# A change to a kernel

A Trainium2 kernel in raw Bass. Each change is traced through the code before it is run; then its result is given, and at the end why.

## The inputs

From the reference program:

~~~python
D_MODEL = 1024
BATCH = 1
SEQ = 1024
DEPTH = 2
DEC_BATCH = 8
DEC_SEQ = 16
PAST_LEN = 256
CHUNK = 64
META = 16
N_HEADS = 16
HEAD_DIM = 64
N_KV_A = 2
WINDOW = 128
WIN_CHUNKS = WINDOW // CHUNK
N_KV_B = 1
N_IDX_HEADS = 8
IDX_DIM = 64
TOPK_MAX = 256
Q_BLOCK = 128
D_FF = 2816
CONV_W = 3
NUM_BUCKETS = 32
MAX_DISTANCE = 128
EPS = 1e-6
N_A = (DEPTH + 1) // 2
N_B = DEPTH // 2
QKV_A = (N_HEADS + 2 * N_KV_A) * HEAD_DIM
QKV_B = (N_HEADS + 2 * N_KV_B) * HEAD_DIM
IN_B = QKV_B + N_IDX_HEADS * IDX_DIM + IDX_DIM + N_IDX_HEADS
SPLIT_B = (N_HEADS * HEAD_DIM, (N_HEADS + N_KV_B) * HEAD_DIM, QKV_B,
           QKV_B + N_IDX_HEADS * IDX_DIM, QKV_B + N_IDX_HEADS * IDX_DIM + IDX_DIM)
kernel_name = "hybrid_swa_sink_dsa_convffn_stream_step"
_drawn_inputs = setup_inputs
def setup_inputs(seed: int = 0) -> dict:
    key = jax.random.key(seed)
    ks = jax.random.split(key, 32)
    f32 = jnp.float32
    nbuf = min(WINDOW, PAST_LEN)
    def nrm(k, shape, scale=1.0):
        return jax.random.normal(k, shape, f32) * scale
    return {
        "x_prompt": nrm(ks[0], (BATCH, SEQ, D_MODEL)),
        "x_sample": nrm(ks[1], (DEC_BATCH, DEC_SEQ, D_MODEL)),
        "cache_meta_k_a": nrm(ks[2], (N_A, DEC_BATCH, META, N_KV_A, HEAD_DIM)),
        "cache_meta_v_a": nrm(ks[3], (N_A, DEC_BATCH, META, N_KV_A, HEAD_DIM)),
        "cache_win_k_a": nrm(ks[4], (N_A, DEC_BATCH, nbuf, N_KV_A, HEAD_DIM)),
        "cache_win_v_a": nrm(ks[5], (N_A, DEC_BATCH, nbuf, N_KV_A, HEAD_DIM)),
        "cache_meta_k_b": nrm(ks[6], (N_B, DEC_BATCH, META, N_KV_B, HEAD_DIM)),
        "cache_meta_v_b": nrm(ks[7], (N_B, DEC_BATCH, META, N_KV_B, HEAD_DIM)),
        "cache_k_b": nrm(ks[8], (N_B, DEC_BATCH, PAST_LEN, N_KV_B, HEAD_DIM)),
        "cache_v_b": nrm(ks[9], (N_B, DEC_BATCH, PAST_LEN, N_KV_B, HEAD_DIM)),
        "cache_kidx_b": nrm(ks[10], (N_B, DEC_BATCH, PAST_LEN, IDX_DIM)),
        "state_conv": nrm(ks[11], (DEPTH, DEC_BATCH, CONV_W - 1, D_FF)),
        "meta_tokens": nrm(ks[12], (META, D_MODEL)),
        "rpe_table": nrm(ks[13], (NUM_BUCKETS, N_HEADS), 0.5),
        "g_attn": 1.0 + nrm(ks[14], (DEPTH, D_MODEL), 0.01),
        "g_ffn": 1.0 + nrm(ks[15], (DEPTH, D_MODEL), 0.01),
        "g_final": 1.0 + nrm(ks[16], (D_MODEL,), 0.01),
        "w_qkv_a": nrm(ks[17], (N_A, D_MODEL, QKV_A), D_MODEL ** -0.5),
        "sinks_a": nrm(ks[18], (N_A, N_HEADS), 0.5),
        "w_o_a": nrm(ks[19], (N_A, N_HEADS * HEAD_DIM, D_MODEL), (N_HEADS * HEAD_DIM) ** -0.5),
        "w_in_b": nrm(ks[20], (N_B, D_MODEL, IN_B), D_MODEL ** -0.5),
        "w_o_b": nrm(ks[21], (N_B, N_HEADS * HEAD_DIM, D_MODEL), (N_HEADS * HEAD_DIM) ** -0.5),
        "w_gate": nrm(ks[22], (DEPTH, D_MODEL, D_FF), D_MODEL ** -0.5),
        "w_up": nrm(ks[23], (DEPTH, D_MODEL, D_FF), D_MODEL ** -0.5),
        "conv_w": nrm(ks[24], (DEPTH, CONV_W, D_FF), CONV_W ** -0.5),
        "conv_b": nrm(ks[25], (DEPTH, D_FF), 0.01),
        "w_down": nrm(ks[26], (DEPTH, D_FF, D_MODEL), D_FF ** -0.5),
    }
def setup_inputs(seed=0):
    import zlib
    import numpy as np
    out = dict(_drawn_inputs(seed))
    spreads = {}
    factors = {'g_attn': 2.943, 'g_ffn': 2.876, 'g_final': 5.714, 'sinks_a': 7.798, 'conv_b': 3.336}
    for name, (base, spread) in spreads.items():
        noise = np.random.default_rng([zlib.crc32(name.encode()), seed]).standard_normal(out[name].shape)
        drawn = base * np.exp(spread * noise) if base else spread * noise
        out[name] = __import__('jax').numpy.asarray(drawn.astype(out[name].dtype))
    for name, factor in factors.items():
        out[name] = (out[name] * factor).astype(out[name].dtype)
    return out
~~~

## The kernel

This version passes the check below. Parts that the changes do not touch are left out, as marked.

~~~python
from contextlib import ExitStack
import numpy as np
import concourse.bass as bass
from concourse import mybir
F32 = mybir.dt.float32
F32R = mybir.dt.float32r
I32 = mybir.dt.int32
I16 = mybir.dt.int16
U16 = mybir.dt.uint16
BF16 = mybir.dt.bfloat16
ALU = mybir.AluOpType
ACT = mybir.ActivationFunctionType
# ... lines 13 to 15 left out
META = 16
# ... lines 17 to 27 left out
D_FF = 2816
# ... lines 29 to 33 left out
KT = D_MODEL // P
FT = D_FF // P
# ... lines 36 to 76 left out
def build(nc, a, out):
    with ExitStack() as ctx:
# ... lines 79 to 106 left out
        gT = sb("gains", [P, KT, 5])
        convT = sb("conv_consts", [P, 2, FT, 20])
        eps = sb("eps", [P, 1])
        cs = sb("conv_ctx", [P, FT, 18])
# ... lines 111 to 152 left out
        XH, XL = x12["xh"], x12["xl"]
# ... lines 154 to 164 left out
        x4 = region(
            4 * (3 * T + 1024) + 96,
            [("ga", [P, GA], F32), ("ac", [P, GA], F32), ("gb", [P, T], F32)],
            [("sq0", [P, T], F32), ("sq1", [P, T], F32), ("acc", [P, T], F32)],
# ... lines 169 to 198 left out
        mm_done = sem("gemm_done")
        evac = [sem("gemm_out0"), sem("gemm_out1")]
        xh_done = sem("x_hi_done")
        xl_done = sem("x_lo_done")
        sq_done = sem("square_done")
        acc_done = sem("squares_added")
# ... lines 205 to 209 left out
        stores = sem("stores")
        chunks = []
        def w_cols(w, c0, n):
            return w[:, c0:c0 + n].rearrange("(k p) n -> p k n", p=P)
# ... lines 214 to 221 left out
        for kind, c0, n in proj_a:
            chunks.append(w_cols(QKV_A_W, c0, n))
        C_WOA = len(chunks)
        for m in range(KT):
            chunks.append(w_cols(a["w_o_a"][0], m * P, P))
        C_FFA = len(chunks)
        C_PB = C_FFA + 3 * FT
        C_WOB = C_PB + len(proj_b)
        C_FFB = C_WOB + KT
        chunk_src = dict(enumerate(chunks))
        for i, (kind, c0, n) in enumerate(proj_b):
            chunk_src[C_PB + i] = w_cols(W_B, c0, n)
        for m in range(KT):
            chunk_src[C_WOB + m] = w_cols(a["w_o_b"][0], m * P, P)
        J_PA = 0
        J_WOA = J_PA + len(proj_a)
        J_FFA = J_WOA + KT
        J_PB = J_FFA + 12 * (FT // 2)
        J_WOB = J_PB + len(proj_b)
        J_FFB = J_WOB + KT
        J_FIN = J_FFB + 12 * (FT // 2)
        def last_job(c):
            def after_norm(base, i):
                return base + i
            if c < C_WOA:
                return after_norm(J_PA, c)
            if c < C_FFA:
                return J_WOA + c - C_WOA
            if c < C_PB:
                return ffn_job(J_FFA, c - C_FFA)
            if c < C_WOB:
                return after_norm(J_PB, c - C_PB)
            if c < C_FFB:
                return J_WOB + c - C_WOB
            return ffn_job(J_FFB, c - C_FFB)
        def ffn_job(base, i):
# ... lines 258 to 260 left out
            jb = base + 4 + 12 * it
            if it == FT // 2 - 1:
                return jb + 7
            return jb + (0, 8, 8, 9, 10, 11)[k]
# ... lines 265 to 320 left out
        PLAN_A, G_END_A = plan(UA, G_ATT_A)
# ... lines 322 to 344 left out
        G_CTX_A = G_END_A
        G_KI = G_CTX_A + 6
# ... lines 347 to 350 left out
        PLAN_B, G_END_B = plan(UB, G_ATT_B)
        G_CTX_B = G_END_B
        G_FIN = G_CTX_B + 6
        NU_B = len(UB)
        NS_B = 2 * (DEC_BATCH + 1)
        parked = sem("residual_parked")
# ... lines 357 to 382 left out
        back = [sem(f"residual_back{i}") for i in range(KT)]
# ... lines 384 to 413 left out
        NORM_G = (0, 2, 1, 3, 4)
# ... lines 415 to 457 left out
        def pre_take_a(eng, copy, g, b, n, is_dve=False):
# ... lines 459 to 470 left out
        def residual(dve, j, m, i=None):
            wait_at(dve, mm_done, j + 1, 12, i)
            dve.tensor_tensor(c3(h[:, m, :]), c3(h[:, m, :]), pse(j), ALU.add).then_inc(evac[j % 2], 1)
        def ffn_act(act, copy, l, j0):
            def tile(F, u, i, jd):
# ... lines 476 to 479 left out
                if jd is not None:
                    wait_at(act, mm_done, jd, 12, i)
                copy(x3["gu_hi"][:, u, :], x4["gb"][:]).then_inc(guh_done, 1)
            F0 = l * FT
            for u in range(2):
                tile(F0 + u, u, None, j0)
            with act.Fori(0, FT // 2 - 1) as i:
                for u in range(2):
                    tile(F0 + 2 + u, u, i, j0 + 4 + 9)
        def ffn_dve(dve, l, j0):
            F0 = l * FT
# ... lines 491 to 494 left out
            def gate(F, u, j, i):
# ... lines 496 to 500 left out
                wait_at(dve, mm_done, j + 1, 12, i)
                src = ps[j % 2]
                dve.tensor_tensor(ga[:, 2:2 + 2 * CH].rearrange("p (c n) -> p c n", c=2), src[:, 0:2, 0:CH],
                                  R[:, 0:2 * CH].rearrange("p (c n) -> p c n", c=2), ALU.mult)
                dve.tensor_tensor(ga[:, 2 + 2 * CH:2 + MAIN], src[:, 2, 0:MAIN - 2 * CH], Rm, ALU.mult)
                dve.tensor_tensor(gs[:, :, 2:], src[:, 2, MAIN - 2 * CH:MAIN - 2 * CH + SAMPLE]
                                  .rearrange("p (b t) -> p b t", b=DEC_BATCH), Rs, ALU.mult).then_inc(evac[j % 2], 1)
                wait_at(dve, cc_done, 2 * F + 1, 4, i)
                dve.tensor_copy(gs[:, :, 0:2], cc[:, 0:16].rearrange("p (b w) -> p b w", b=DEC_BATCH)).then_inc(cc_done, 1)
                wait_at(dve, evac[j % 2], j // 2 + 1, 6, i)
# ... lines 511 to 514 left out
                dve.tensor_scalar(ac, ga[:, 0:GA - 2], cc[:, 16:17], cc[:, 19:20], ALU.mult, ALU.add).then_inc(conv_step, 1)
                for w in (1, 2):
                    wait_at(dve, conv_step, 3 * F + w, 6, i)
                    dve.scalar_tensor_tensor(ac, ga[:, w:w + GA - 2], cc[:, 16 + w:17 + w], ac, ALU.mult, ALU.add).then_inc(conv_step, 1)
            def up(F, u, j, i):
                wait_at(dve, gul_done, F, 2, i)
                wait_at(dve, mm_done, j + 1, 12, i)
                dve.tensor_tensor(c3(gb[:]), pse(j), c3(R[:]), ALU.mult).then_inc(evac[j % 2], 1)
                wait_at(dve, evac[j % 2], j // 2 + 1, 6, i)
                wait_at(dve, gel_done, F + 1, 2, i)
                ac = x4["ac"]
                dve.tensor_tensor(gb[:, 0:MAIN], gb[:, 0:MAIN], ac[:, 0:MAIN], ALU.mult)
                acs = ac[:, 2 + MAIN:GA].rearrange("p (b w) -> p b w", b=DEC_BATCH)[:, :, 0:DEC_SEQ]
                gv = gb[:, MAIN:MAIN + SAMPLE].rearrange("p (b t) -> p b t", b=DEC_BATCH)
                dve.tensor_tensor(gv, gv, acs, ALU.mult).then_inc(prod_done, 1)
                wait_at(dve, guh_done, F + 1, 2, i)
                dve.tensor_tensor(x3["gu_lo"][:, u, :], gb[:], x3["gu_hi"][:, u, :].bitcast(F32),
                                  ALU.subtract).then_inc(gul_done, 1)
            dve.memset(ga[:, 0:2], 0.0).then_inc(pad_ga, 1)
            dve.wait_ge(pad_ga, l + 1)
            gate(F0, 0, j0, None)
            up(F0, 0, j0 + 1, None)
            gate(F0 + 1, 1, j0 + 2, None)
            up(F0 + 1, 1, j0 + 3, None)
            jb = j0 + 4
            with dve.Fori(0, FT // 2 - 1) as i:
                gate(F0 + 2, 0, jb, i)
                for m in range(KT):
                    residual(dve, jb + 1 + m, m, i)
# ... lines 544 to 551 stand in the diff
                if g % 2 != who:
                    continue
                n = min(4, FT - 4 * gi) * P
                eng.wait_ge(pe_tr, g + 1)
                copy(x3["ctx_rows"][:, 4 * gi * P:4 * gi * P + n], tb[g % 2][0:18, 0:n]).then_inc(tr_out[g % 2], 1)
# ... lines 557 to 609 left out
        def pre_take_b(eng, copy, g, b, n, is_dve=False):
# ... lines 611 to 618 left out
        def _(sp):
# ... lines 620 to 627 left out
            def load_ffn(l, c0):
# ... lines 629 to 632 left out
                for c, w, f in ((0, gate, 0), (1, up, 0), (2, gate, 1), (3, up, 1)):
                    one(c0 + c, w_cols(w, f * P, P), c0 + c - 1)
                with sp.Fori(0, FT // 2 - 1) as i:
# ... lines 636 to 638 left out
                    for k, src in enumerate(srcs):
# ... lines 640 to 643 left out
                        one(c0 + 4 + k, src, c0 + 4 + k - 1 + 6 * i)
                for k in range(2):
                    one(c0 + 64 + k, a["w_down"][l][(FT - 2 + k) * P:(FT - 1 + k) * P, :]
                        .rearrange("p (m n) -> p m n", m=KT), c0 + 63 + k)
# ... lines 648 to 681 left out
            for c in range(3, C_WOA):
# ... lines 683 to 686 left out
            sp.wait_ge(evac[j % 2], j // 2 + 1)
            sp.dma_start(x4["kt0"][64:128, :], x4["kt0"][0:64, :]).then_inc(kdup, 16)
            sp.dma_start(x4["kt1"][0:64, :], x4["kt1"][64:128, :]).then_inc(kdup, 16)
            for c in range(C_WOA, C_WOA + 3):
# ... lines 691 to 693 left out
            for g in range(KV_A):
                for p in range(2):
                    for h2 in range(4):
                        hd = 8 * g + 2 * h2 + p
                        r = slice(64 * p + 16 * h2, 64 * p + 16 * h2 + 16)
                        for c0, n, o in ((16, 16, 127 + 128), (32, 128, 127)):
                            sp.dma_start(x4["sbias_a"][r, g, c0:c0 + n], bass.AP(
                                tensor=bias_dram.tensor, offset=hd * S + o, ap=[[FLEN - 1, 16], [1, n]])).then_inc(sb_in, 16)
            sp.wait_ge(mm_done, J_WOA)
# ... lines 703 to 732 left out
            for b in range(DEC_BATCH):
                r = slice(DEC_SEQ * b, DEC_SEQ * (b + 1))
                sp.dma_start(wk[b, keep:, :], x12["ktok"][r, 1, :]).then_inc(stores, 16)
                sp.dma_start(wv[b, keep:, :], rreg["vsam"][r, :]).then_inc(stores, 16)
            sp.dma_start(wk[:, 0:keep, :], ck[:, DEC_SEQ:, :]).then_inc(stores, 16)
            sp.dma_start(wv[:, 0:keep, :], cv[:, DEC_SEQ:, :]).then_inc(stores, 16)
            sp.dma_start(out[2][0, 0].rearrange("w g d -> w (g d)"), x12["ktok"][:, 0, :]).then_inc(stores, 16)
            sp.dma_start(out[3][0, 0].rearrange("w g d -> w (g d)"), x12["vtok"][:, QT - 1, :]).then_inc(stores, 16)
            sp.dma_start(out[4][0, 0].rearrange("w g d -> w (g d)"), x12["ktok"][0:META, 2, :]).then_inc(stores, 16)
            sp.dma_start(out[5][0, 0].rearrange("w g d -> w (g d)"), x12["vmeta"][:]).then_inc(stores, 16)
            sp.wait_ge(stores, 16 * 22)
            for c in range(C_WOA + 3, C_FFA):
                load_w(c)
            load_ffn(0, C_FFA)
            for c in range(C_PB, C_PB + 3):
                load_w(c)
            store_ctx(0, G_CTX_A)
            for par in range(2):
                sp.wait_ge(evac[par], (J_PB - par + 1) // 2)
# ... lines 752 to 756 left out
            sp.wait_ge(mm_done, J_PB)
# ... lines 758 to 769 left out
            sp.wait_ge(evac[J_PB % 2], J_PB // 2 + 1)
            sp.dma_start(x4["kit2"][64:128, :], x4["kit"][0:64, :]).then_inc(ki_dup, 16)
            for par in range(2):
                g = G_KI + par
# ... lines 774 to 776 left out
            sp.dma_start(out[8][0, 0].rearrange("(a p) d -> p a d", p=P), kitok[:, 0:8, 0:HD]).then_inc(stores, 16)
            sp.dma_start(out[16][0].rearrange("b t d -> (b t) d"), kitok[:, 8, 0:HD]).then_inc(stores, 16)
# ... lines 779 to 791 left out
            for p in range(2):
                for h2 in range(8):
                    for c0, n, o in ((16, 16, 127 + 128), (160, 128, 127)):
                        sp.dma_start(x4["sbias_b"][16 * h2:16 * h2 + 16, p, c0:c0 + n], bass.AP(
# ... lines 796 to 803 left out
            for kv, (ip, im, isam) in enumerate(((6, 9, 14), (7, 10, 15))):
                d = slice(HD * kv, HD * (kv + 1))
                sp.dma_start(out[ip][0, 0, :, 0].rearrange("(a p) d -> p a d", p=P), kvtok[:, 0:8, d]).then_inc(stores, 16)
                sp.dma_start(out[im][0, 0, :, 0], kvtok[0:META, 9, d]).then_inc(stores, 16)
                sp.dma_start(out[isam][0, :, :, 0].rearrange("b t d -> (b t) d"), kvtok[:, 8, d]).then_inc(stores, 16)
# ... lines 809 to 823 left out
            sp.wait_ge(stores, 16 * 30)
            for b in range(3):
                load_stream(b)
            for c in range(C_PB + 12, C_WOB + 3):
# ... lines 828 to 830 left out
            sp.wait_ge(mm_done, J_WOB)
# ... lines 832 to 835 left out
            for c in range(C_WOB + 3, C_FFB):
                if c == C_WOB + 5:
                    sp.wait_ge(s_pv, NU_A + NU_B)
                    for m in range(KT):
                        sp.dma_start(h[:, m, :], park_dram[:, m * T:(m + 1) * T]).then_inc(back[m], 16)
                load_w(c)
            load_ffn(1, C_FFB)
            sp.wait_ge(mm_done, J_FIN - KT)
            gf = a["g_final"]
            sp.dma_start(x12["gfin"][:], bass.AP(tensor=gf.tensor, offset=0, ap=[[0, P], [1, D_MODEL]])).then_inc(gf_in, 16)
            store_ctx(1, G_CTX_B)
            for tt in range(9):
# ... lines 848 to 850 left out
                sp.dma_start(dst, x12["yt"][:, tt, :]).then_inc(stores, 16)
            sp.wait_ge(stores, 16 * (22 + 8 + 9))
            sp.wait_ge(ctx_out, 64)
        @block.gpsimd
        def _(pool):
            def split(c, n=P, waits=None):
                pool.wait_ge(w_raw[c % 2], 16 * (c // 2 + 1))
                if c >= 3:
                    pool.wait_ge(mm_done, last_job(c - 3) + 1)
                pool.tensor_copy(whi[c % 3][:, :, 0:n], raw[c % 2][:, :, 0:n]).then_inc(w_hi_done, 1)
                pool.wait_ge(w_hi_done, c + 1)
                pool.tensor_tensor(wlo[c % 3][:, :, 0:n], raw[c % 2][:, :, 0:n],
# ... lines 863 to 878 stand in the diff
                        job = last_job(c - 3)
                        assert last_job(c + 3) - job == 12
                        pool.wait_ge(w_raw[c % 2], 16 * (c // 2 + 1) + 48 * i)
                        pool.nop(nofuse=True)
                        pool.wait_ge(mm_done, job + 1 + 12 * i)
# ... lines 884 to 887 left out
                        pool.tensor_tensor(wlo[c % 3][:], raw[c % 2][:], whi[c % 3][:].bitcast(F32),
                                           ALU.subtract).then_inc(w_split, 1)
                for c in range(c0 + 64, c0 + 66):
                    split(c)
            def stage_rows(b, base, n):
                pool.wait_ge(mm_done, J_WOB if base else J_WOA)
                for par in range(2):
                    pool.wait_ge(evac[par], ((J_WOB if base else J_WOA) - par + 1) // 2)
# ... lines 896 to 899 left out
                if base:
                    pool.wait_ge(w_split, C_WOB + 3)
                else:
                    pool.wait_ge(w_split, C_WOA + 3)
# ... lines 904 to 920 left out
            for c in range(C_WOA):
                split(c)
                if c == 0:
                    add_squares(0)
            for c in range(C_WOA, C_WOA + 3):
                split(c)
            pool.wait_ge(s_srow, 2)
            pool.wait_ge(s_zero, 2)
            for n, u in enumerate(UA):
# ... lines 930 to 932 left out
                pool.wait_ge(pe_tr, UA[n - 3]["t_end"]) if n >= 3 else pool.wait_ge(mm_done, J_WOA)
                src = sinkn[:, u["h"]:u["h"] + 1] if u["kind"] == "prompt" else srow[:, u["g"], 2:3]
                pool.tensor_copy(x12["xa"][:, n % 3, 0:1], src).then_inc(s_sink, 1)
                if u["kind"] == "prompt":
# ... lines 937 to 944 stand in the diff
                pool.wait_ge(evac[j % 2], j // 2 + 1)
# ... lines 946 to 952 stand in the diff
                    scale_rows(i - 2)
            for i in range(len(proj_b) - 2, len(proj_b)):
                split(C_WOB + i - len(proj_b) + 2)
                scale_rows(i)
            split(C_WOB + 2)
# ... lines 958 to 964 left out
            for n in range(NS_B, NU_B):
# ... lines 966 to 970 left out
                    pool.wait_ge(srch, tile_masks(u["t"]))
                stage_head(n, u, NU_A)
                pool.wait_ge(s_qz, NU_A - 2 * (DEC_BATCH + 1) + n - NS_B + 1)
                if n >= NS_B + 2:
# ... lines 975 to 982 stand in the diff
        def _(pe):
            def tr_free(g):
                if g >= 2:
                    pe.wait_ge(tr_out[g % 2], g // 2)
            def gemm(c, j, x_hi, x_lo, n=P, gate=None):
                pe.wait_ge(w_split, c + 1)
                if j >= 2:
                    pe.wait_ge(evac[j % 2], j // 2)
                wh, wl = whi[c % 3], wlo[c % 3]
                for k in range(KT):
                    if gate is not None:
                        pe.wait_ge(xl_done, gate + k + 1)
# ... lines 995 to 998 left out
                mm.then_inc(mm_done, 1)
            def square_sum(m, g):
                pe.wait_ge(acc_done, 7 * (m + 1))
                pe.wait_ge(tr_out[0], (g + 1) // 2)
                pe.wait_ge(tr_out[1], g // 2)
                for i in range(NCH):
                    if i == 2:
# ... lines 1006 to 1012 stand in the diff
                for k in range(1, 4):
                    gemm(c0 + k, j0 + k, XH, XL)
                def job(c, j, i, n_it):
                    pe.wait_ge(w_split, c + 1 + 6 * i)
                    pe.nop(nofuse=True)
                    pe.wait_ge(evac[j % 2], j // 2 + 6 * i)
                    pe.nop(nofuse=True)
                    wh, wl = whi[c % 3], wlo[c % 3]
                    for k in range(KT):
                        for w, x in ((wh, XH), (wh, XL), (wl, XH)):
                            for m_ in range(NCH):
                                mm = pe.matmul(ps[j % 2][:, m_, 0:CH], w[:, k, :], x[:, k, m_ * CH:(m_ + 1) * CH],
                                               start=(k == 0 and w is wh and x is XH), stop=(k == KT - 1 and w is wl))
                    mm.then_inc(mm_done, 1)
                def down(c, j, i, f_done):
                    pe.wait_ge(w_split, c + 2 + 6 * i)
                    pe.nop(nofuse=True)
                    pe.wait_ge(gul_done, f_done + 2 * i)
                    pe.nop(nofuse=True)
                    for m_ in range(KT):
                        pe.wait_ge(evac[(j + m_) % 2], (j + m_) // 2 + 6 * i)
                        pe.nop(nofuse=True)
                        for u in range(2):
                            wh, wl = whi[(c + u) % 3], wlo[(c + u) % 3]
                            for w, x in ((wh, guh), (wh, gul), (wl, guh)):
                                for i_ in range(NCH):
                                    mm = pe.matmul(ps[(j + m_) % 2][:, i_, 0:CH], w[:, m_, :], x[:, u, i_ * CH:(i_ + 1) * CH],
                                                   start=(u == 0 and w is wh and x is guh), stop=(u == 1 and w is wl))
                        mm.then_inc(mm_done, 1)
                jb = j0 + 4
                with pe.Fori(0, FT // 2 - 1) as i:
                    job(c0 + 4, jb, i, 0)
                    down(c0 + 5, jb + 1, i, gu0 + 2)
                    job(c0 + 7, jb + 9, i, 0)
# ... lines 1047 to 1052 stand in the diff
                for gi in range(6):
                    tr_free(g0 + gi)
                    for f in range(4 * gi, min(4 * gi + 4, FT)):
                        mm = pe.transpose(tb[(g0 + gi) % 2][0:18, (f - 4 * gi) * P:(f - 4 * gi + 1) * P], cs[:, f, :], ident[:])
                    mm.then_inc(pe_tr, 1)
# ... lines 1058 to 1103 left out
            def constants():
                pe.wait_ge(const_in, 16 * N_CONST)
                for l in range(2):
                    g = G_X + l
                    tr_free(g)
                    for f in range(FT):
# ... lines 1110 to 1115 left out
            for i, (kind, _, n) in enumerate(proj_a):
                gemm(i, J_PA + i, XH, XL, n, gate=0 if i == 0 else None)
# ... lines 1118 to 1124 left out
            pe.wait_ge(evac[j % 2], j // 2 + 1)
# ... lines 1126 to 1158 left out
            def prompt_a(n, u):
# ... lines 1160 to 1166 left out
                else:
                    c0 = META + P * (t - 1)
                    pe.matmul(far[n % 2][:, 0:META], lhs, k[:, 0:META], start=True, stop=True)
                    mm = pe.matmul(far[n % 2][:, META:272], lhs, k[:, c0:c0 + BAND], start=True, stop=True)
# ... lines 1171 to 1189 left out
            for par in range(2):
                pe.wait_ge(evac[par], (J_WOA - par + 1) // 2)
            pe.wait_ge(tr_out[0], (G_ATT_A + 1) // 2)
            pe.wait_ge(tr_out[1], G_ATT_A // 2)
            attention(UA, PLAN_A, {"pre": pre_a, "stream": stream_a, "prompt": prompt_a, "op": rreg["opa"],
                                   "x": lambda n: x12["xa"][:, n % 3, :], "unit0": 0, "pair0": 0}, values_a)
            pe.wait_ge(pad_done, 1)
            pe.wait_ge(tr_out[0], (G_END_A + 1) // 2)
# ... lines 1198 to 1205 stand in the diff
            pe.wait_ge(ss_out, 9)
            pe.wait_ge(evac[J_PB % 2], J_PB // 2 + 1)
            for par in range(2):
                g = G_KI + par
                tr_free(g)
                for i, tt in enumerate((range(0, 5), range(5, 9))[par]):
# ... lines 1212 to 1214 left out
            gemm(C_PB + 2, J_PB + 2, XH, XL)
            def index_products(n0, n1):
                pe.wait_ge(ki_dup, 16)
                pe.wait_ge(ki_zero, 2)
                for par in range(2):
                    j = J_PB + (3 if n0 == 0 else 5) - 1 - par
                    pe.wait_ge(evac[j % 2], j // 2 + 1)
# ... lines 1222 to 1234 left out
            gemm(C_PB + 3, J_PB + 3, XH, XL)
            gemm(C_PB + 4, J_PB + 4, XH, XL)
# ... lines 1237 to 1268 left out
            gemm(C_PB + 5, J_PB + 5, XH, XL)
            gemm(C_PB + 6, J_PB + 6, XH, XL)
            gemm(C_PB + 7, J_PB + 7, XH, XL)
            pe.wait_ge(p_scaled, 1)
            for gi in range(3):
                if gi == 2:
                    gemm(C_PB + 8, J_PB + 8, XH, XL)
# ... lines 1276 to 1282 left out
            for i in range(9, len(proj_b)):
                gemm(C_PB + i, J_PB + i, XH, XL)
# ... lines 1285 to 1339 left out
            for par in range(2):
                pe.wait_ge(evac[par], (J_WOB - par + 1) // 2)
            pe.wait_ge(masks, 1)
            pe.wait_ge(tor_in, 16)
            attention(UB, PLAN_B, {"pre": pre_b, "stream": stream_b, "prompt": prompt_b, "op": rreg["opa"],
                                   "x": lambda n: x12["xb"][:, n % 3, :], "unit0": NU_A, "pair0": NP_A}, values_b)
            pe.wait_ge(pad_done, 2)
            pe.wait_ge(tr_out[0], (G_END_B + 1) // 2)
# ... lines 1348 to 1355 stand in the diff
            for tt in range(9):
                c = cols(tt) if tt < 8 else slice(MAIN, MAIN + SAMPLE)
                mm = pe.matmul(far[0][:, tt:tt + 1], x4["acc"][:, c], mean_w[:, 0:1], start=True, stop=True)
            mm.then_inc(mm_done, 1)
            for gi in range(18):
# ... lines 1361 to 1367 left out
        def take_rows(eng, copy, g):
            eng.wait_ge(pe_tr, g + 1)
            bank = tb[g % 2]
            if g == 0:
                src, dst = bank[:, 0:40].rearrange("p (k n) -> p k n", k=KT), gT[:]
# ... lines 1373 to 1380 left out
            elif g < G_X + 2:
                src, dst = bank[:, 0:20 * FT].rearrange("p (f n) -> p f n", f=FT), convT[:, g - G_X]
# ... lines 1383 to 1396 left out
                ins = copy(x12["ktok"][0:META, 2, :], bank[0:META, 2 * P:3 * P])
            ins.then_inc(tr_out[g % 2], 1)
        @block.scalar
        def _(act):
# ... lines 1401 to 1411 stand in the diff
                    if k >= 3:
                        act.wait_ge(acc_done, 7 * m + k - 2)
                    act.activation(dst[:], h[:, k, :], ACT.Square).then_inc(sq_done, 1)
                for i in range(NCH if m < 4 else 0):
                    act.wait_ge(ss_done, 3 * m + i + 1)
                    act.activation(R[:, i * CH:(i + 1) * CH], tb[i % 2][:, 0:CH], ACT.Sqrt, bias=eps[:, 0:1]).then_inc(ss_out, 1)
            def attention(units, steps, x_of, w_of, op, out_lo, pt, pt_w, unit0, pair0, pre):
                nu = len(units)
                for s in steps:
# ... lines 1421 to 1435 left out
                    if n < nu:
# ... lines 1437 to 1441 left out
                        act.activation(x, x, ACT.Exp, bias=mn[:, n % 4:n % 4 + 1], scale=-1.0,
# ... lines 1443 to 1464 left out
            norm(0, 0)
            for g in range(G_X, G_LOAD):
                take_rows(act, copy, g)
            act.wait_ge(mm_done, J_WOA)
# ... lines 1469 to 1471 left out
            attention(UA, PLAN_A, lambda n: x12["xa"][:, n % 3, :], lambda u: u["w"] + 1, rreg["opa"], XL,
                      lambda n: x12["pta"][:, n % 2, :], 384, 0, 0, pre_take_a)
            norm(1, J_FFA)
            ffn_act(act, copy, 0, J_FFA)
            take_ctx(act, copy, G_CTX_A, 1)
            norm(2, J_PB)
# ... lines 1478 to 1498 left out
            def counts(view, cand_at, n_before):
                act.wait_ge(cand_new, cand_at)
                for k, c in enumerate(ACT_COLS):
# ... lines 1502 to 1505 left out
                    act.activation(out_, x, ACT.Sign, bias=candm[:, c:c + 1], scale=-1.0,
                                   accum_out=cnt[:, c:c + 1]).then_inc(act_cnt, 1)
            def take_projection(i):
                j = J_PB + i
                act.wait_ge(mm_done, j + 1)
                if i == 5:
                    copy(c3(x4["kt2"][:]), pse(j)).then_inc(evac[j % 2], 1)
                else:
                    copy(c3(q[:, i - 6, :]), pse(j), -HD ** -0.5).then_inc(evac[j % 2], 1)
# ... lines 1515 to 1527 left out
                    take_projection(after[n])
                if n in kv_after:
                    take_kv_b(kv_after[n])
            attention(UB, PLAN_B, lambda n: x12["xb"][:, n % 3, :], lambda u: u["w"], rreg["opa"], XL,
# ... lines 1532 to 1563 stand in the diff
                    n = s["n"]
                    for g, what in s["pre"]:
                        pre(dve, copy, g, what, n, True)
                    if n < nu:
                        dve.wait_ge(s_scores, unit0 + n + 1)
# ... lines 1569 to 1577 left out
                    if s["ot"] is not None:
# ... lines 1579 to 1581 left out
                        if u["kind"] == "prompt":
                            c = cols(u["t"])
                            ins = dve.tensor_tensor(out_lo[:, u["h"] // 2, c], bank[:, 0:P],
                                                    OH[:, u["h"] // 2, c].bitcast(F32), ALU.subtract)
                        else:
                            for p in range(2):
                                dst, src = stream_out(out_lo, u, p, bank)
                                hi, _ = stream_out(OH, u, p, bank)
                                if src is not None:
                                    ins = dve.tensor_tensor(dst, src, hi.bitcast(F32), ALU.subtract)
                        ins.then_inc(tr_out[g % 2], 1)
                    take_probs(dve, copy, s, units, pt, "dve", unit0)
                    if between is not None:
                        between(n)
            dve.memset(mean_w[:], 1.0 / D_MODEL).then_inc(dve_setup, 1)
            dve.memset(h[:, :, T - 2:T], 0.0).then_inc(dve_setup, 1)
# ... lines 1598 to 1604 stand in the diff
            for i, (kind, c0, _) in enumerate(proj_a):
                j = J_PA + i
                dve.wait_ge(mm_done, j + 1)
                src = pse(j)
                if kind == "k":
                    dve.tensor_tensor(c3(x4["kt0"][0:64, :]), src[0:64], c3(R[0:64, :]), ALU.mult)
                    ins = dve.tensor_tensor(c3(x4["kt1"][64:128, :]), src[64:128], c3(R[64:128, :]), ALU.mult)
                elif kind == "v":
                    ins = dve.tensor_tensor(c3(x4["vf"][:]), src, c3(R[:]), ALU.mult)
                else:
                    ins = dve.scalar_tensor_tensor(c3(q[:, c0 // P, :]), src, -HD ** -0.5, c3(R[:]), ALU.mult, ALU.mult)
                ins.then_inc(evac[j % 2], 1)
            dve.wait_ge(mm_done, J_WOA)
# ... lines 1618 to 1620 left out
            dve.wait_ge(mm_done, J_WOA)
# ... lines 1622 to 1636 left out
            def reduce_a(n, u):
# ... lines 1638 to 1644 left out
                    hd = u["h"]
                    if u["t"] == 0 and hd == 0:
                        mask_window()
                    bias = ca[:, hd, 0:272] if u["t"] else ca[:, hd, 128:272]
                    sink = sinkn[:, hd:hd + 1]
# ... lines 1650 to 1661 stand in the diff
            dve.wait_ge(parked, 16)
            dve.wait_ge(ctx_out, 32)
            def take_qi(i):
                j = J_PB + 1 + i
                dve.wait_ge(mm_done, j + 1)
# ... lines 1667 to 1670 left out
                dve.tensor_tensor(x3["qis"][:, :, i, :], src[:, 2, o:o + SAMPLE].rearrange("p (b t) -> p b t", b=DEC_BATCH),
                                  R[:, MAIN:MAIN + SAMPLE].rearrange("p (b t) -> p b t", b=DEC_BATCH), ALU.mult)
                dve.tensor_tensor(c3(dst[:]), pse(j), c3(R[:]), ALU.mult).then_inc(evac[j % 2], 1)
# ... lines 1674 to 1677 left out
            for par in range(2):
                g = G_KI + par
                dve.wait_ge(pe_tr, g + 1)
                n = (5, 4)[par]
                src = tb[g % 2][:, 0:72 * n].rearrange("p (k c) -> p k c", k=n)
                dve.tensor_copy(kitok[:, 5 * par:5 * par + n, 0:HD], src[:, :, 0:HD])
                dve.tensor_scalar(kitok[:, 5 * par:5 * par + n, HD:], src[:, :, HD:], wi_scale, None, ALU.mult).then_inc(tr_out[g % 2], 1)
            dve.memset(x4["kit"][64:128, :], 0.0).then_inc(ki_zero, 1)
            take_qi(1)
            def add_scores(n):
# ... lines 1688 to 1692 left out
                if hd == 0:
                    dve.tensor_scalar(dst, src, w, None, ALU.mult).then_inc(ix_acc, 1)
                else:
                    dve.wait_ge(ix_acc, n - 5)
                    dve.scalar_tensor_tensor(dst, src, w, dst, ALU.mult, ALU.add).then_inc(ix_acc, 1)
# ... lines 1698 to 1706 left out
            for b in range(DEC_BATCH):
# ... lines 1708 to 1710 left out
                dve.tensor_scalar(x, x, x3["wi_rows"][:, b:b + 1], None, ALU.mult).then_inc(ix_acc, 1)
# ... lines 1712 to 1728 left out
            def counts(view, n_before, i=None, per=0):
                for k, c in enumerate(DVE_COLS):
# ... lines 1731 to 1733 left out
                    dve.tensor_scalar(unread[k % 2][:, 0:x.shape[1]], x, candm[:, c:c + 1], None, ALU.is_lt, ALU.add,
# ... lines 1735 to 1742 left out
            done(dve.tensor_tensor(tmp, M_, K_, ALU.mult))
            done(dve.tensor_tensor(kk, W_, tmp, ALU.subtract))
            done(dve.tensor_tensor(need, K_, N1, ALU.subtract))
            counts(high_half, COUNTS["sign"])
            done(dve.tensor_tensor(pred, cnt, kk, ALU.is_le))
            done(dve.tensor_scalar(sign, pred, 2.0, -1.0, ALU.mult, ALU.add))
            done(dve.tensor_tensor(need, need, pred, ALU.mult))
            done(dve.tensor_tensor(need, need, N1, ALU.add))
            done(dve.tensor_tensor(need, need, M_, ALU.mult))
            done(dve.tensor_tensor(kk, W_, need, ALU.subtract))
            def flip(fill):
                for c in range(7):
                    x = search_cols(c)
                    ins = dve.tensor_scalar(x, x, sign[:, c:c + 1], None, ALU.mult)
# ... lines 1757 to 1760 left out
            def bits(view, kind, top, rounds, unroll):
# ... lines 1762 to 1766 left out
                with dve.Fori(0, rounds) as i:
                    for j in range(unroll):
                        wait_at(dve, cand_new, CAND[kind] + j, unroll, i)
                        dve.tensor_scalar(above, candm, bv[:, j + 1:j + 2], None, ALU.subtract).then_inc(srch, 1)
# ... lines 1771 to 1773 left out
                        dve.scalar_tensor_tensor(candm, pred, bv[:, j:j + 1], above, ALU.mult, ALU.add).then_inc(cand_new, 1)
                    wait_at(dve, cand_new, CAND[kind] + unroll, unroll, i)
                    dve.tensor_scalar(bv, bv, 2.0 ** -unroll, None, ALU.mult).then_inc(srch, 1)
# ... lines 1777 to 1783 left out
            for c in range(7):
                ins = dve.scalar_tensor_tensor(low_kept(c), high_half(c), high[:, c:c + 1], low_half(c), ALU.is_equal, ALU.mult)
            done(ins)
            dve.tensor_scalar(candm, candm, 0.5, None, ALU.add).then_inc(cand_new, 1)
            dve.wait_ge(cand_new, CAND["above"])
            counts(high_half, COUNTS["above"])
            done(dve.tensor_tensor(kk, kk, W_, ALU.add))
            done(dve.tensor_tensor(kk, kk, cnt, ALU.subtract))
# ... lines 1792 to 1795 left out
            done(dve.tensor_tensor(thr, above, sign, ALU.mult))
# ... lines 1797 to 1800 left out
            def mask_step(c, k, start):
# ... lines 1802 to 1806 left out
                if k == 0:
                    dve.tensor_scalar(x, x, sign[:, c:c + 1], None, ALU.mult).then_inc(srch, 1)
# ... lines 1809 to 1813 left out
                elif k == 2:
                    dve.tensor_scalar(B, x, t1, None, ALU.is_gt, ALU.add, accum_out=cnt[:, c:c + 1]).then_inc(srch, 1)
                elif k == 3:
                    dve.tensor_scalar(A, x, t1, None, ALU.is_equal)
                    dve.tensor_tensor(n1, K_[:, c:c + 1], cnt[:, c:c + 1], ALU.subtract).then_inc(srch, 1)
                elif k == 4:
                    dve.tensor_tensor_scan(B, A, A, 0.0, ALU.add, ALU.bypass).then_inc(srch, 1)
                elif k == 5:
                    dve.scalar_tensor_tensor(A, B, n1, A, ALU.is_le, ALU.mult).then_inc(srch, 1)
                elif k == 6:
                    dve.scalar_tensor_tensor(A, x, t1, A, ALU.is_gt, ALU.add).then_inc(srch, 1)
                elif k == 7:
                    dve.tensor_scalar(x, A, -BIG, BIG, ALU.mult, ALU.add).then_inc(srch, 1)
# ... lines 1827 to 1842 left out
            def reduce_b(n, u):
                x = x12["xb"][:, n % 3, 0:u["w"]]
                m = mn[:, n % 4:n % 4 + 1]
                if u["kind"] == "stream":
                    p = u["p"]
                    bias = x4["sbias_b"][:, p, 0:288] if u["b"] >= 0 else x4["sbias_b"][:, p, 16:32]
                    dve.tensor_tensor_reduce(x, far[n % 2][:, 0:u["w"]], bias, 1.0, BIG, ALU.add, ALU.min,
# ... lines 1850 to 1856 left out
                if w > nw:
                    init = mnf[:, n % 4:n % 4 + 1]
                    dve.tensor_tensor_reduce(x[:, 0:w - nw], far[n % 2][:, 0:w - nw], mask_b(u["t"])[:, 0:w - nw],
                                             1.0, BIG, ALU.add, ALU.min, init).then_inc(s_far, 1)
                    far_count[0] += 1
                    dve.wait_ge(s_far, far_count[0])
                dve.tensor_tensor_reduce(x[:, w - nw:w], near[:, 0:nw], x12["comb"][:, n % 2, 0:nw],
                                         1.0, init, ALU.add, ALU.min, m).then_inc(s_red, 1)
            far_count = [0]
            first_mask = step[0] + MASK_STEPS
            def mask_between(n):
                c, k = divmod(n, MASK_STEPS)
# ... lines 1869 to 1881 stand in the diff
            dve.wait_ge(gf_in, 16)
            for gi in range(18):
                g = G_FIN + gi
                tt, kk = divmod(gi, 2)
                dve.wait_ge(pe_tr, g + 1)
                dve.scalar_tensor_tensor(x12["yt"][:, tt, 512 * kk:512 * (kk + 1)], tb[g % 2][:], rs_f[:, tt:tt + 1],
                                         x12["gfin"][:, 512 * kk:512 * (kk + 1)], ALU.mult, ALU.mult).then_inc(tr_out[g % 2], 1)
# ... lines 1889 to 1912 left out
~~~

## The check

Each version is built for the chip and then run in the instruction-level simulator with its race detector on. The run must end, and the outputs must be finite and agree with the reference within bounds. A version can fail by a data race, a semaphore race, a deadlock, NaN or inf, wrong values, a read of memory that it has not written, or a refusal by the build. The simulator fills memory that was never written with NaN and refuses most reads of bytes that still belong to an earlier tile.

## Change 1, to the kernel above

~~~diff
--- before.py
+++ after.py
@@ -544,8 +544,7 @@
                 up(F0 + 2, 0, jb + 9, i)
                 gate(F0 + 3, 1, jb + 10, i)
                 up(F0 + 3, 1, jb + 11, i)
-            for m in range(KT):
-                residual(dve, jb + 12 * (FT // 2 - 1) + m, m)
+            take_ctx(dve, dve.tensor_copy, G_CTX_B if l else G_CTX_A, 0)
         def take_ctx(eng, copy, g0, who):
             for gi in range(6):
                 g = g0 + gi
@@ -863,16 +862,17 @@
                                    whi[c % 3][:, :, 0:n].bitcast(F32), ALU.subtract).then_inc(w_split, 1)
             def add_squares(m):
                 for k in range(1, KT, 2):
-                    pool.wait_ge(sq_done, 8 * m + k + 1)
-                    if k > 1:
-                        pool.wait_ge(acc_done, 7 * m + k - 1)
-                    src = x4["sq0"]
-                    pool.tensor_tensor(x4["acc"][:], x4["acc"][:], src[:], ALU.add).then_inc(acc_done, 1)
+                    add_one(m, k)
+            def add_one(m, k):
+                pool.wait_ge(sq_done, 8 * m + k + 1)
+                if k > 1:
+                    pool.wait_ge(acc_done, 7 * m + k - 1)
+                pool.tensor_tensor(x4["acc"][:], x4["acc"][:], x4["sq0"][:], ALU.add).then_inc(acc_done, 1)
             def split_ffn(c0, m):
-                for c in range(c0, c0 + 4):
-                    if c == c0 + 3:
-                        add_squares(m)
+                for c in range(c0 - 5, c0 + 4):
                     split(c)
+                    if c in (c0 - 4, c0 - 2, c0, c0 + 2):
+                        add_one(m, c - c0 + 5)
                 with pool.Fori(0, FT // 2 - 1) as i:
                     for k in range(6):
                         c = c0 + 4 + k
@@ -937,8 +937,6 @@
                     pool.wait_ge(s_sink, n + 1)
                     stage_head(n, u, 0)
                     pool.wait_ge(s_qz, n - 2 * (DEC_BATCH + 1) + 1)
-            for c in range(C_WOA + 3, C_FFA):
-                split(c)
             split_ffn(C_FFA, 1)
             def scale_rows(i):
                 j = J_PB + i
@@ -946,7 +944,7 @@
                 dst = x4["kt2"][:] if i == 5 else q[:, i - 6, :]
                 pool.tensor_tensor(dst, dst, R[:], ALU.mult).then_inc(p_scaled, 1)
             for i, (kind, c0, n) in enumerate(proj_b):
-                if i == 3:
+                if i == 1:
                     add_squares(2)
                 split(C_PB + i, n)
                 if i - 2 >= 5:
@@ -975,8 +973,6 @@
                     pool.wait_ge(s_red, NU_A + n - 1)
                 pool.tensor_tensor(x12["comb"][:, n % 2, 0:w], x12["bb"][:, u["h"], BAND - w:BAND],
                                    mask_b(u["t"])[:, u["w"] - w:u["w"]], ALU.add).then_inc(comb_done, 1)
-            for c in range(C_WOB + 3, C_FFB):
-                split(c)
             split_ffn(C_FFB, 3)
             add_squares(4)
         @block.tensor
@@ -1006,7 +1002,7 @@
                         pe.wait_ge(ss_out, 3 * m + 1)
                     pe.matmul(tb[i % 2][:, 0:CH], mean_w[:], x4["acc"][:, i * CH:(i + 1) * CH],
                               start=True, stop=True).then_inc(ss_done, 1)
-            def ffn(c0, j0, m, gu0):
+            def ffn(c0, j0, m, gu0, g_ctx):
                 guh, gul = x3["gu_hi"], x3["gu_lo"]
                 gemm(c0, j0, XH, XL, gate=8 * m)
                 square_sum(m, G_END_A if m == 1 else G_END_B)
@@ -1047,6 +1043,7 @@
                     job(c0 + 8, jb + 10, i, 0)
                     job(c0 + 9, jb + 11, i, 0)
                 it = FT // 2 - 1
+                ctx_transposes(m // 2, g_ctx)
                 down(c0 + 4 + 6 * it, jb + 12 * it, 0, gu0 + FT)
             def ctx_transposes(l, g0):
                 pe.wait_ge(conv_step, 3 * FT * (l + 1))
@@ -1198,8 +1195,7 @@
             pe.wait_ge(tr_out[1], G_END_A // 2)
             for m_ in range(KT):
                 gemm(C_WOA + m_, J_WOA + m_, OH, XL)
-            ffn(C_FFA, J_FFA, 1, 0)
-            ctx_transposes(0, G_CTX_A)
+            ffn(C_FFA, J_FFA, 1, 0, G_CTX_A)
             gemm(C_PB, J_PB, XH, XL, HD + IDX_HEADS, gate=16)
             square_sum(2, G_KI)
             gemm(C_PB + 1, J_PB + 1, XH, XL)
@@ -1348,8 +1344,7 @@
             pe.wait_ge(tr_out[1], G_END_B // 2)
             for m_ in range(KT):
                 gemm(C_WOB + m_, J_WOB + m_, OH, XL)
-            ffn(C_FFB, J_FFB, 3, FT)
-            ctx_transposes(1, G_CTX_B)
+            ffn(C_FFB, J_FFB, 3, FT, G_CTX_B)
             for par in range(2):
                 pe.wait_ge(evac[par], (J_FIN - par + 1) // 2)
             pe.wait_ge(acc_done, 7 * 5)
@@ -1401,11 +1396,12 @@
             def copy(dst, src, scale=1.0):
                 return act.activation(dst, src, ACT.Copy, scale=scale)
             def norm(m, j_prev):
-                if m:
-                    for par in range(2):
-                        act.wait_ge(evac[par], (j_prev - par + 1) // 2)
-                    act.wait_ge(mm_done, j_prev)
+                if m == 1:
+                    act.wait_ge(stores, 16 * 22)
                 for k in range(KT):
+                    if m:
+                        j = j_prev - KT + k
+                        act.wait_ge(evac[j % 2], j // 2 + 1)
                     if m < 4:
                         copy(XH[:, k, :], h[:, k, :], gT[:, k, NORM_G[m]:NORM_G[m] + 1]).then_inc(xh_done, 1)
                     dst = x4["acc"] if k == 0 else x4["sq0"] if k % 2 else x4["sq1"]
@@ -1532,32 +1528,46 @@
                       pt_b, 0, NU_A, NP_A, pre_take_b)
             norm(3, J_FFB)
             ffn_act(act, copy, 1, J_FFB)
+            take_ctx(act, copy, G_CTX_B, 1)
             norm(4, J_FIN)
-            take_ctx(act, copy, G_CTX_B, 1)
             act.wait_ge(mm_done, J_FIN + 1)
             act.activation(rs_f[:], far[0][:, 0:9], ACT.Sqrt, bias=eps[:, 0:1]).then_inc(rs_out, 1)
         @block.vector
         def _(dve):
             def copy(dst, src):
                 return dve.tensor_copy(dst, src)
-            def norm(m):
-                for k in range(KT):
-                    if m < 4:
-                        dve.wait_ge(xh_done, 8 * m + k + 1)
-                        g = gT[:, k, NORM_G[m]:NORM_G[m] + 1]
-                        dve.scalar_tensor_tensor(XL[:, k, :], h[:, k, :], g, XH[:, k, :].bitcast(F32),
-                                                 ALU.mult, ALU.subtract).then_inc(xl_done, 1)
-                    if k and k % 2 == 0:
-                        dve.wait_ge(sq_done, 8 * m + k + 1)
-                        dve.wait_ge(acc_done, 7 * m + k - 1)
-                        dve.tensor_tensor(x4["acc"][:], x4["acc"][:], x4["sq1"][:], ALU.add).then_inc(acc_done, 1)
-                if m == 4:
-                    return
+            def low_part(m, k):
+                dve.wait_ge(xh_done, 8 * m + k + 1)
+                g = gT[:, k, NORM_G[m]:NORM_G[m] + 1]
+                dve.scalar_tensor_tensor(XL[:, k, :], h[:, k, :], g, XH[:, k, :].bitcast(F32),
+                                         ALU.mult, ALU.subtract).then_inc(xl_done, 1)
+            def add_square(m, k):
+                if k and k % 2 == 0:
+                    dve.wait_ge(sq_done, 8 * m + k + 1)
+                    dve.wait_ge(acc_done, 7 * m + k - 1)
+                    dve.tensor_tensor(x4["acc"][:], x4["acc"][:], x4["sq1"][:], ALU.add).then_inc(acc_done, 1)
+            def scale(m):
                 for i in range(NCH):
                     dve.wait_ge(ss_out, 3 * m + i + 1)
                     r = R[:, i * CH:(i + 1) * CH]
                     dve.reciprocal(r, r).then_inc(r_done, 1)
                 dve.wait_ge(r_done, 3 * (m + 1))
+            def add_and_norm(m, j0):
+                for k in range(KT + 1):
+                    if k < KT:
+                        if m == 3:
+                            dve.wait_ge(back[k], 16)
+                        residual(dve, j0 + k, k)
+                    if k:
+                        if m == 2:
+                            low_part(m, k - 1)
+                        add_square(m, k - 1)
+                if m in (1, 3):
+                    dve.wait_ge(mm_done, j0 + KT)
+                    for k in range(KT):
+                        low_part(m, k)
+                if m < 4:
+                    scale(m)
             def attention(units, steps, reduce_unit, out_lo, pt, unit0, pair0, pre, between=None):
                 nu = len(units)
                 for s in steps:
@@ -1598,7 +1608,10 @@
             dve.memset(eps[:], EPS).then_inc(dve_setup, 1)
             for g in range(0, G_X, 2):
                 take_rows(dve, copy, g)
-            norm(0)
+            for k in range(KT):
+                low_part(0, k)
+                add_square(0, k)
+            scale(0)
             dve.wait_ge(const_in, 16 * N_CONST)
             dve.tensor_tensor(sinkn[:], row15, sinkn[:], ALU.subtract).then_inc(s_srow, 1)
             dve.tensor_tensor(srow[:, :, 2], srow[:, :, 1], srow[:, :, 0], ALU.subtract).then_inc(s_srow, 1)
@@ -1650,12 +1663,9 @@
                 dve.tensor_tensor_reduce(x, far[n % 2][:, 0:u["w"]], bias, 1.0, sink, ALU.add, ALU.min,
                                          m).then_inc(s_red, 1)
             attention(UA, PLAN_A, reduce_a, XL, lambda n: x12["pta"][:, n % 2, :], 0, 0, pre_take_a)
-            for m_ in range(KT):
-                residual(dve, J_WOA + m_, m_)
-            norm(1)
+            add_and_norm(1, J_WOA)
             ffn_dve(dve, 0, J_FFA)
-            take_ctx(dve, copy, G_CTX_A, 0)
-            norm(2)
+            add_and_norm(2, J_PB - KT)
             dve.wait_ge(sq_done, 24)
             dve.wait_ge(mm_done, J_PB + 1)
             dve.tensor_tensor(c3(x4["kit"][0:72, :]), pse(J_PB)[0:72], c3(R[0:72, :]), ALU.mult).then_inc(evac[J_PB % 2], 1)
@@ -1869,13 +1879,9 @@
                 if c < 6:
                     mask_step(c, k, first_mask + MASK_STEPS * c)
             attention(UB, PLAN_B, reduce_b, XL, pt_b, NU_A, NP_A, pre_take_b, mask_between)
-            for m_ in range(KT):
-                dve.wait_ge(back[m_], 16)
-                residual(dve, J_WOB + m_, m_)
-            norm(3)
+            add_and_norm(3, J_WOB)
             ffn_dve(dve, 1, J_FFB)
-            norm(4)
-            take_ctx(dve, copy, G_CTX_B, 0)
+            add_and_norm(4, J_FIN - KT)
             dve.wait_ge(rs_out, 1)
             dve.reciprocal(rs_f[:], rs_f[:]).then_inc(r_done, 1)
             dve.wait_ge(r_done, 13)
~~~

### Trace

**Step 1. The hunks in order.**
- `ffn_dve`: the last 8 residuals leave; `take_ctx(dve, ..., 0)` enters (`tb`, `x3["ctx_rows"]`, `pe_tr`, `tr_out`).
- Pool: `add_one` is factored out; `split_ffn` starts at `c0 - 5` and interleaves the four odd adds (`w_split`, `sq_done`, `acc_done`, `x4`).
- Pool: the loops over `C_WOA + 3..C_FFA` and `C_WOB + 3..C_FFB` go; `add_squares(2)` moves from i == 3 to i == 1.
- PE: `ctx_transposes` moves before the final `down`.
- ACT `norm`: a wait per k on `evac`, and a `stores` wait for m == 1; `take_ctx` for B moves before `norm(4)`.
- DVE: `norm` becomes `low_part`, `add_square`, `scale` and `add_and_norm`, with residuals interleaved.

**Step 2. Are the same chunks split, in order?** KT = 8, so C_FFA = C_WOA + 8 and `range(c0 - 5, c0 + 4)` is C_WOA+3 .. C_FFA+3. That is the removed loop plus the old four. The adds follow c0-4, c0-2, c0, c0+2 with k = c-c0+5 = 1, 3, 5, 7. B is identical with C_WOB. `w_split` and `w_hi_done` keep one increment per chunk in order.

**Step 3. Can Pool stop on an add that needs a later split (m = 1)?**
- k = 1, after C_WOA+4: needs `sq_done` 10, so residuals 0 and 1, so gemms 0 and 1. Those chunks are split.
- k = 3, after C_WOA+6: needs `sq_done` 12, so gemm 3, and `acc_done` 9. DVE gives 9 in loop trip k = 3, after residual 3. Available.
- k = 5, after C_FFA: needs gemm 5 and `acc_done` 11, given in DVE trip 5.
- k = 7, after C_FFA+2: that split waits `mm_done` J_WOA+8; gemm 7 uses C_WOA+7, split three chunks earlier. `acc_done` 13 comes in trip 7.
- Then `split(c0 + 3)` waits for job J_FFA. PE's gemm there waits `xl_done` 8+k+1, which DVE gives after `mm_done` J_WOA+8. No cycle.

**Step 4. The sq buffers.** ACT at k >= 3 waits `acc_done` 7m+k-2, the add that read the same buffer two trips back. ACT k = 3 overwrites `sq0` after add 1 (8 for m = 1); k = 7 after add 5. The adds chain on `acc_done` 7m+k-1, so Pool and DVE never update `acc` together. Add 1 waits `sq_done` 8m+2, which covers ACT's k = 0 write of `acc`.

**Step 5. ACT's evac waits.** `norm(1, J_FFA)` uses j = J_WOA+k; `norm(2, J_PB)` uses J_PB-8+k; 3 and 4 use J_WOB+k and J_FIN-8+k. In `ffn_dve` the removed residuals had j = j0+4+120+m = j0+124+m, and J_PB = J_FFA+132, so `add_and_norm(2, J_PB - KT)` has the same indices. Value j//2+1 is the one that job j's evacuation produces. Each h slice is therefore read after its residual completes.

**Step 6. Is XH overwritten while PE reads it?** For m = 2 the last readers are the gate and up jobs, before the final down in PE order. The Trainium skill says matmuls complete in program order, so `mm_done` for down 0 covers them. The down reads only `guh` and `gul`. For m = 1 the output projection reads `OH` and `XL`. `XL` is guarded by `dve.wait_ge(mm_done, j0 + KT)` in `m in (1, 3)`. `OH`'s definition is left out. In attention it is live while `x12["xa"]` and `x12["ktok"]` are, which suggests that it is not the XH storage, but no printed line proves that.

**Step 7. Other tenants of x12.** Stores read `x12["ktok"]`, `vtok`, `vmeta` and `rreg["vsam"]`. Formerly gemm 3 needed a load issued after `stores` 16*22; now ACT writes XH after residual 0. `act.wait_ge(stores, 16 * 22)` supplies the order. SP needs nothing from `norm(1)` to reach that count. For m = 3, `stores` 16*30 precedes the stream loads and C_WOB's weights, so residual 0 implies it.

**Step 8. x4 overlays.** `acc` covers the end of `ac` and most of `gb`; `sq0` and `sq1` cover `ga` and `ac`. In `norm(2)` the first write follows the final down 0, which waits `gul_done`, after the last gb read. On the way into the FFN, `scale` waits all three `ss_out` before `dve.memset(ga[:, 0:2])`, so PE's acc reads are over. In attention A, `kt0` and `sbias_a` are read before residual 0.

**Step 9. Context transposes before the down.** `conv_step` 3*FT*(l+1) (66 for l = 0, 132 for l = 1) needs the last gate, hence job jb+10, already issued. `tr_free` needs DVE's and ACT's `take_ctx`. DVE reaches it after the last `up`, which needs `guh_done` from ACT's last tile and not the final down. ACT goes from `ffn_act` to `take_ctx` in both layers, now before `norm(4)`. Had B's remained after `norm(4)`, ACT would wait on residuals while PE waited on ACT; the move removes that cycle. The writer of `cs` is left out.

**Step 10. Does writing `x3["ctx_rows"]` hit `gu_hi` or `gu_lo`?** Formerly the copies followed the down; now DVE and ACT write while PE may read gu. The x3 region's lists are left out. Side by side they need 2*2*1170*4 + 2816*4 = 29984 bytes; overlap is neither shown nor excluded. This stays open.

**Step 11. Norm 2 and i == 1.** `split(C_PB)` needs job J_FFA+123 (chunk 63, k = 5, it = 9), before the final down. Then `add_squares(2)` needs residuals 0..7, whose down uses chunks 64 and 65, already split. PE's gemm C_PB waits `xl_done` 24, from `low_part(2, 7)` in trip 8, then `acc_done` 21. Both arrive. `low_part(2, k-1)` waits `xh_done`, which implies that residual's completion, so the same-engine read of h is ordered.

**Step 12. Banks and the tail.** `square_sum(2, G_KI)` waits both `tr_out` for every context group, so `tb` is drained. For m = 3 residual k waits `back[k]`. For m = 4 there is neither `low_part` nor `scale`; `r_done` reaches 12+1 = 13. `gfin` loads after `mm_done` J_FIN-8, when all XH and XL reads are over. No new operand breaks an engine rule: Pool touches SBUF only.

**Step 13. Weighing.** The printed waits close with right counts and no cycle. The riskiest new access closed by a printed line is ACT's early XH write over the stored tokens, closed by `act.wait_ge(stores, 16 * 22)`. The remaining exposure is a possible overlap of `ctx_rows` with the gu tiles, which would be a data race, but no printed line shows it. The forecast is a pass.

Verdict before the run: it passes the check (chance of passing: 77 in 100).

### Result

The version passed the check.

## Why change 1 passed

A near version deadlocked:

~~~text
DeadlockException: Deadlock detected!
simulate(): machine quiescent with 25 timeline(s) still parked — deadlock:
  core 0 I-15654: parked on SemWait { wait: SyncWait { sync_type: semaphore, id: 127, ant_name: Some("squares_added"), wait_mode: sem_ge_imm, wait_value: Some(15), wait_reg: None }, receive_overhead_ns: 8 }
  core 0 I-1828: parked on SemWait { wait: SyncWait { sync_type: semaphore, id: 121, ant_name: Some("gemm_done"), wait_mode: sem_ge_imm, wait_value: Some(150), wait_reg: None }, receive_overhead_ns: 35 }
[cut]
~~~

From that version to this one:

~~~diff
--- before.py
+++ after.py
@@ -945,5 +945,5 @@
                 pool.tensor_tensor(dst, dst, R[:], ALU.mult).then_inc(p_scaled, 1)
             for i, (kind, c0, n) in enumerate(proj_b):
-                if i == 2:
+                if i == 1:
                     add_squares(2)
                 split(C_PB + i, n)
~~~

The riskiest place is where Pool adds the squares of norm 2. `add_and_norm(2, J_PB - KT)` interleaves residuals with `add_square`: on trip 3 DVE takes residual 3, then waits `acc_done` 7*2+2-1 = 15, Pool's first add. Residuals 4 to 7 follow that wait. The final `down` cannot finish without residuals 4 and 5, because each job waits for the evacuation two jobs back.

Pool must therefore reach that add without waiting for the whole down. `if i == 1:` ensures this: only `split(C_PB)` precedes it, and that waits for job J_FFA+123, an up job before the down.

With `if i == 2:`, `split(C_PB + 1)` comes first. Its slot held chunk C_FFA+64, whose `last_job` is `jb + 7` = J_FFA+131 = J_PB-1. It waits `mm_done` J_PB. With ten projections (QKV_A = 1280), J_PB = 10+8+132 = 150.

The message shows `squares_added` parked at 15 and `gemm_done` at 150. It names no engines. In the code, DVE on trip 3 and ACT at k = 3 of `norm(2, J_PB)` both wait for `squares_added` 15, so the printed line may be either; the wait for 150 is likely Pool's. In the kernel before the change, `i == 3` was safe because DVE took all residuals before any norm add. The rule comes from the code's waits.

On a chip. No chip run of this version is shown, and a pass in the simulator leaves that open.

The trace in hindsight. The forecast was right. Step 11 decided it: `split(C_PB)` "needs job J_FFA+123 (chunk 63, k = 5, it = 9), before the final down", and chunks 64 and 65 are already split. Both recount correctly. It did not follow the wait for 15 on DVE's trip 3, nor show that one more split would close a cycle, and step 13 ranked another access as riskiest. Steps 6 and 10 rested on left-out lines: the storage of `OH`, and whether `ctx_rows` overlaps the gu tiles; step 9 left the writer of `cs` open. The simulator reported no race or wrong value from any of them; the run settles this for the checker only. The `take_ctx` cycle that step 9 describes is not run.

To carry over. When evacuations are interleaved with a sum shared by two engines, check that the other engine reaches its first add without a weight-slot wait on a job that needs the later evacuations; compute `last_job` for every split placed before that add.
